# Interleave the rest of the mixer output projection with the last filler units, and start the cross-attention queries during its second half

A Trainium2 kernel in Tile, reviewed for correctness before it was run.

## The reference

~~~python
import jax, jax.numpy as jnp
from jax import lax
import numpy as np
D_MODEL = 1024
BATCH = 1
SEQ = 1024
DEPTH = 1
N_MEM = 256
D_MIX = D_MODEL
ML_HEADS = 4
ML_DH = D_MIX // 2 // ML_HEADS
ML_W = ML_HEADS * ML_DH
ML_CHUNK = 64
CONV_W = 4
FX_HEADS = 8
FX_DH = (D_MIX - ML_W) // FX_HEADS
FX_W = FX_HEADS * FX_DH
Q_BLOCK = 128
X_HEADS = 4
X_DH = D_MODEL // X_HEADS
D_FF = 4 * D_MODEL
EPS = 1e-6
IN_SIZES = (2 * ML_W, ML_W, ML_W, ML_HEADS, ML_HEADS, FX_W, FX_W, FX_W, FX_HEADS)
IN_COLS = 4 * ML_W + 2 * ML_HEADS + 3 * FX_W + FX_HEADS
kernel_name = "hymba_mlstm_fox_hybrid"
def rmsnorm(x, g):
    xf = x.astype(jnp.float32)
    y = xf * lax.rsqrt(jnp.mean(xf * xf, axis=-1, keepdims=True) + EPS)
    return (y * g.astype(jnp.float32)).astype(x.dtype)
def causal_conv(u, w, b):
    S = u.shape[1]
    up = jnp.pad(u, ((0, 0), (CONV_W - 1, 0), (0, 0)))
    out = b
    for j in range(CONV_W):
        out = out + up[:, j:j + S] * w[j]
    return out
def mlstm_chunkwise(q, k, v, ig, lf):
    B, S, H, dh = q.shape
    nc = S // ML_CHUNK
    k = k * (dh ** -0.5)
    def to_chunks(t):
        t = t.reshape((B, nc, ML_CHUNK) + t.shape[2:])
        return jnp.moveaxis(t, (1, 3), (0, 2))
    causal = jnp.tril(jnp.ones((ML_CHUNK, ML_CHUNK), dtype=bool))
    def body(carry, xs):
        C, n, m = carry
        qc, kc, vc, ic, fc = xs
        b = jnp.cumsum(fc, axis=-1)
        g = b[..., -1]
        dmat = b[..., :, None] - b[..., None, :] + ic[..., None, :]
        dmat = jnp.where(causal, dmat, -jnp.inf)
        m_inter = b + m[..., None]
        m_t = jnp.maximum(m_inter, jnp.max(dmat, axis=-1))
        scores = jnp.einsum('bhtd,bhsd->bhts', qc, kc) * jnp.exp(dmat - m_t[..., None])
        inter = jnp.exp(m_inter - m_t)
        num = (jnp.einsum('bhts,bhsd->bhtd', scores, vc)
               + inter[..., None] * jnp.einsum('bhed,bhtd->bhte', C, qc))
        den = scores.sum(-1) + inter * jnp.einsum('bhd,bhtd->bht', n, qc)
        h = num / jnp.maximum(jnp.abs(den), jnp.exp(-m_t))[..., None]
        a = g[..., None] - b + ic
        m_new = jnp.maximum(g + m, jnp.max(a, axis=-1))
        decay = jnp.exp(g + m - m_new)
        wa = jnp.exp(a - m_new[..., None])
        C_new = decay[..., None, None] * C + jnp.einsum('bhs,bhse,bhsd->bhed', wa, vc, kc)
        n_new = decay[..., None] * n + jnp.einsum('bhs,bhsd->bhd', wa, kc)
        return (C_new, n_new, m_new), h
    init = (jnp.zeros((B, H, dh, dh), jnp.float32), jnp.zeros((B, H, dh), jnp.float32),
            jnp.zeros((B, H), jnp.float32))
    _, hs = lax.scan(body, init, (to_chunks(q), to_chunks(k), to_chunks(v), to_chunks(ig), to_chunks(lf)))
    hs = jnp.moveaxis(hs, (0, 2), (1, 3))
    return hs.reshape(B, S, H, dh)
def forgetting_attention(q, k, v, lf):
    B, S, H, dh = q.shape
    nb = S // Q_BLOCK
    cT = jnp.cumsum(lf, axis=1).transpose(0, 2, 1)
    qb = q.reshape(B, nb, Q_BLOCK, H, dh).transpose(1, 0, 2, 3, 4)
    cb = cT.reshape(B, H, nb, Q_BLOCK).transpose(2, 0, 1, 3)
    kpos = jnp.arange(S)
    scale = dh ** -0.5
    def block(args):
        qi, ci, blk = args
        qpos = blk * Q_BLOCK + jnp.arange(Q_BLOCK)
        s = jnp.einsum('bqhd,bkhd->bhqk', qi, k, preferred_element_type=jnp.float32) * scale
        s = s + (ci[..., :, None] - cT[..., None, :])
        s = jnp.where(qpos[:, None] >= kpos[None, :], s, -jnp.inf)
        p = jax.nn.softmax(s, axis=-1)
        return jnp.einsum('bhqk,bkhd->bqhd', p.astype(v.dtype), v)
    out = lax.map(block, (qb, cb, jnp.arange(nb)))
    return out.transpose(1, 0, 2, 3, 4).reshape(B, S, H, dh)
def cross_attention(h, memn, w_q, w_kv, w_o):
    B, S, D = h.shape
    M = memn.shape[1]
    q = (h @ w_q).reshape(B, S, X_HEADS, X_DH)
    k, v = jnp.split(memn @ w_kv, 2, axis=-1)
    k = k.reshape(B, M, X_HEADS, X_DH)
    v = v.reshape(B, M, X_HEADS, X_DH)
    s = jnp.einsum('bqhd,bmhd->bhqm', q, k, preferred_element_type=jnp.float32) * (X_DH ** -0.5)
    p = jax.nn.softmax(s, axis=-1)
    o = jnp.einsum('bhqm,bmhd->bqhd', p.astype(v.dtype), v).reshape(B, S, D)
    return o @ w_o
def setup_inputs(seed: int = 0) -> dict:
    key = jax.random.key(seed)
    ks = jax.random.split(key, 24)
    f32 = jnp.float32
    def w(k, shape, fan_in):
        return jax.random.normal(k, shape, f32) * (fan_in ** -0.5)
    def gain(k, shape):
        return 1.0 + 0.1 * jax.random.normal(k, shape, f32)
    def small(k, shape):
        return 0.01 * jax.random.normal(k, shape, f32)
    return {
        "x": jax.random.normal(ks[0], (BATCH, SEQ, D_MODEL), f32),
        "mem": jax.random.normal(ks[1], (BATCH, N_MEM, D_MODEL), f32),
        "ln1": gain(ks[2], (DEPTH, D_MODEL)),
        "w_in": w(ks[3], (DEPTH, D_MODEL, IN_COLS), D_MODEL),
        "ml_conv_w": w(ks[4], (DEPTH, CONV_W, 2 * ML_W), CONV_W),
        "ml_conv_b": small(ks[5], (DEPTH, 2 * ML_W)),
        "ml_b_i": small(ks[6], (DEPTH, ML_HEADS)),
        "ml_b_f": 3.0 + 0.1 * jax.random.normal(ks[7], (DEPTH, ML_HEADS), f32),
        "ml_norm": gain(ks[8], (DEPTH, ML_W)),
        "fx_b_f": 3.0 + 0.1 * jax.random.normal(ks[9], (DEPTH, FX_HEADS), f32),
        "w_out": w(ks[10], (DEPTH, D_MIX, D_MODEL), D_MIX),
        "ln_x": gain(ks[11], (DEPTH, D_MODEL)),
        "ln_mem": gain(ks[12], (DEPTH, D_MODEL)),
        "w_xq": w(ks[13], (DEPTH, D_MODEL, D_MODEL), D_MODEL),
        "w_xkv": w(ks[14], (DEPTH, D_MODEL, 2 * D_MODEL), D_MODEL),
        "w_xo": w(ks[15], (DEPTH, D_MODEL, D_MODEL), D_MODEL),
        "ln2": gain(ks[16], (DEPTH, D_MODEL)),
        "w_ff1": w(ks[17], (DEPTH, D_MODEL, D_FF), D_MODEL),
        "w_ff2": w(ks[18], (DEPTH, D_FF, D_MODEL), D_FF),
        "ln_f": gain(ks[19], (D_MODEL,)),
    }
def reference(x, mem, ln1, w_in, ml_conv_w, ml_conv_b, ml_b_i, ml_b_f, ml_norm, fx_b_f, w_out,
              ln_x, ln_mem, w_xq, w_xkv, w_xo, ln2, w_ff1, w_ff2, ln_f):
    B, S, _ = x.shape
    splits = [int(v) for v in np.cumsum(IN_SIZES)[:-1]]
    for l in range(DEPTH):
        h = rmsnorm(x, ln1[l])
        z = h @ w_in[l]
        ml_qk, ml_v, ml_o, ml_i, ml_f, fx_q, fx_k, fx_v, fx_f = jnp.split(z, splits, axis=-1)
        ml_qk = jax.nn.silu(causal_conv(ml_qk, ml_conv_w[l], ml_conv_b[l]))
        mq, mk = jnp.split(ml_qk.astype(jnp.float32), 2, axis=-1)
        mq = mq.reshape(B, S, ML_HEADS, ML_DH)
        mk = mk.reshape(B, S, ML_HEADS, ML_DH)
        mv = ml_v.astype(jnp.float32).reshape(B, S, ML_HEADS, ML_DH)
        ig = ml_i.astype(jnp.float32) + ml_b_i[l].astype(jnp.float32)
        lf = jax.nn.log_sigmoid(ml_f.astype(jnp.float32) + ml_b_f[l].astype(jnp.float32))
        mh = mlstm_chunkwise(mq, mk, mv, ig, lf)
        mh = mh * lax.rsqrt(jnp.mean(mh * mh, axis=-1, keepdims=True) + EPS)
        mh = mh * ml_norm[l].astype(jnp.float32).reshape(ML_HEADS, ML_DH)
        ml_out = (mh.reshape(B, S, ML_W) * jax.nn.sigmoid(ml_o.astype(jnp.float32))).astype(x.dtype)
        fq = fx_q.reshape(B, S, FX_HEADS, FX_DH)
        fk = fx_k.reshape(B, S, FX_HEADS, FX_DH)
        fv = fx_v.reshape(B, S, FX_HEADS, FX_DH)
        flf = jax.nn.log_sigmoid(fx_f.astype(jnp.float32) + fx_b_f[l].astype(jnp.float32))
        fx_out = forgetting_attention(fq, fk, fv, flf).reshape(B, S, FX_W)
        x = x + jnp.concatenate([ml_out, fx_out], axis=-1) @ w_out[l]
        x = x + cross_attention(rmsnorm(x, ln_x[l]), rmsnorm(mem, ln_mem[l]), w_xq[l], w_xkv[l], w_xo[l])
        u = jax.nn.relu(rmsnorm(x, ln2[l]) @ w_ff1[l])
        x = x + (u * u) @ w_ff2[l]
    return rmsnorm(x, ln_f)
_drawn_inputs = setup_inputs
def setup_inputs(seed=0):
    import zlib
    import numpy as np
    out = dict(_drawn_inputs(seed))
    spreads = {}
    factors = {'ml_conv_b': 8.0,
     'ml_b_i': 64.0,
     'ml_b_f': 30.192,
     'fx_b_f': 31.696,
     'ln_x': 5.23,
     'ln_mem': 3.704}
    for name, (base, spread) in spreads.items():
        noise = np.random.default_rng([zlib.crc32(name.encode()), seed]).standard_normal(out[name].shape)
        drawn = base * np.exp(spread * noise) if base else spread * noise
        out[name] = __import__('jax').numpy.asarray(drawn.astype(out[name].dtype))
    for name, factor in factors.items():
        out[name] = (out[name] * factor).astype(out[name].dtype)
    return out
~~~

## The kernel before

This version passed the check below.

Parts that the change does not touch are left out, as marked.

~~~python
from contextlib import ExitStack, contextmanager
import numpy as np
import concourse.bass as bass
import concourse.tile as tile
from concourse import mybir
from concourse._compat import with_exitstack
F32 = mybir.dt.float32
F32R = mybir.dt.float32r
AF = mybir.ActivationFunctionType
ALU = mybir.AluOpType
PSUM = bass.MemoryType.PSUM
DRAM = bass.MemoryType.DRAM
COMPUTE = (mybir.EngineType.PE, mybir.EngineType.Activation, mybir.EngineType.DVE, mybir.EngineType.Pool)
P = 128
T = 1024
TH = 512
D = 1024
KT = D // P
NM = 256
MLH = 4
FXH = 8
FXD = 64
XH = 4
DFF = 4096
KX = 1
CA, CB = {0: (2, 2), 1: (1, 2), 2: (1, 4)}[KX]
EPS = 1e-6
BIG = 1e30
# ... lines 29 to 35 left out
def hybrid_layer(ctx: ExitStack, tc: tile.TileContext, a: dict, out: bass.AP):
    nc = tc.nc
    v, s, g = nc.vector, nc.scalar, nc.gpsimd
    pool = ctx.enter_context(tc.tile_pool(name="sb", bufs=1))
    psum = ctx.enter_context(tc.tile_pool(name="ps", bufs=1, space=PSUM))
    dram = ctx.enter_context(tc.tile_pool(name="dr", bufs=1, space=DRAM))
# ... lines 42 to 45 left out
    def sb(tag, shape, bufs, dt=F32):
        return pool.tile(shape, dt, tag=tag, name=name(tag), bufs=bufs)
    def act(dt=F32R):
        return sb("act", [P, 8, TH], 7, dt)
    def quarters(dt=F32):
        t = act(dt).rearrange("p (i a) b -> p i (a b)", i=4)
        return [t[:, i] for i in range(4)]
    BUFS = dict(a=1, b=2, c=2, d=2, e=2, f=2, p=2, y=1)
# ... lines 54 to 62 left out
    PBUFS = dict(sc=3, mm=1, m2=1, tp=2, ov=1)
    def ps_tile(tag):
        return psum.tile([P, 512], F32, tag=tag, name=name(tag), bufs=PBUFS[tag])
# ... lines 66 to 72 left out
    banks = ["mm", "tp", "m2", "tp"]
    def mm():
        tag = banks[turn[0] % len(banks)]
        turn[0] += 1
        return ps_tile(tag)
    def const(n, shape, dt=F32):
        return pool.tile(shape, dt, tag=n, name=n, bufs=1)
# ... lines 80 to 98 left out
    vec = const("vec", [P, a["vec"].shape[1]])
    def split(hi, lo, src, scale=None):
        if scale is None:
            s.activation(hi, src, AF.Copy)
# ... lines 103 to 109 left out
    def in_order(engines=COMPUTE):
# ... lines 111 to 114 left out
        for i in traced[start:]:
            if i.engine not in engines:
                continue
            if i.engine in last_of:
                tc.add_manual_dep(
# ... lines 120 to 124 left out
            last_of[i.engine] = i.name
    def rotate(*tags):
        spare[tags] = spare.get(tags, -1) + 1
        return w2(tags[spare[tags] % len(tags)])
    def weights(src, n=1024):
        return weight_parts(weight_load(src, n))
    last_raw = []
# ... lines 132 to 135 left out
    def weight_parts(raw):
# ... lines 137 to 140 left out
        return hi, lo
    def mm3(ps, w, x, first, last, more=False):
        nc.tensor.matmul(ps, w[1], x[0], start=first, stop=False, skip_group_check=more)
        nc.tensor.matmul(ps, w[0], x[1], start=False, stop=False, skip_group_check=more)
        nc.tensor.matmul(ps, w[0], x[0], start=False, stop=last, skip_group_check=more)
    def both(pair, f):
        return f(pair[0]), f(pair[1])
    def rsqrt_guess(out_, sums, scale, n, over=None):
        var = col("var", n)
        if over is None:
# ... lines 151 to 170 left out
    def sum_cols(ps, src, n):
        for t in range(n):
            nc.tensor.matmul(ps[:, t : t + 1], src[:, t * P : (t + 1) * P], ones, start=True, stop=True)
    def square_sum(acc, x, first, by=s, add=v):
        sq = acc if first else w2("c")[:, : x.shape[-1]]
        if by is s:
# ... lines 177 to 179 left out
        if not first:
            add.tensor_tensor(out=acc, in0=sq, in1=acc, op=ALU.add)
    def rsqrt_sums(acc, r, nt, parts=1, bank=None, over=None, how=rsqrt_cols):
        ps = (bank or ov_)()
        for t in range(nt):
# ... lines 185 to 188 left out
    rowd = dram.tile([4, T], F32, name="rowd")
    def to_row(dst, cols, n, at, bank=None):
        ps = (bank or ov_)()
        nc.tensor.transpose(ps[:n, :P], cols, ident)
# ... lines 193 to 197 left out
    rcol = const("rcol", [P, 8])
    def proj(w, x, tiles, kn=KT, order=None, into=None):
        wv = both(w, lambda t: t.rearrange("p (k c) -> p k c", k=kn))
        for half, n in order or [(hf, n) for n in range(tiles) for hf in range(2)]:
# ... lines 202 to 205 left out
    VEC = {}
# ... lines 207 to 210 left out
    kxd = dram.tile([XH, P, 2, 2, NM], F32, name="kxd")
    vxd = dram.tile([XH, P, 2, 2, NM], F32, name="vxd")
    hmd = dram.tile([P, 2, KT, NM], F32, name="hmd")
# ... lines 214 to 262 left out
    GC = 16
    WV = 256 + GC
# ... lines 265 to 288 left out
    GW = 12
# ... lines 290 to 359 left out
    rows = dram.tile([MLH, T], F32, name="rows")
    left = dram.tile([MLH, TH], F32, name="left")
    gcol = const("gcol", [P, 8, MLH])
    emc = const("emc", [P, 8, MLH])
    decay = dram.tile([2, 2, GW, T], F32, name="decay")
# ... lines 365 to 462 left out
    mix = dram.tile([2, 2, P, KT, TH], F32, name="mix")
    facd = dram.tile([MLH, T], F32, name="facd")
# ... lines 465 to 532 left out
    fqk = dram.tile([2, 2, 4, P, T], F32, name="fqk")
# ... lines 534 to 542 left out
    fvd = dram.tile([FXH, P, 8, 2 * FXD], F32, name="fvd")
# ... lines 544 to 718 left out
    x1d = dram.tile([P, KT, TH], F32, name="x1d")
# ... lines 720 to 731 left out
    def rest_ahead():
        for hf in range(2):
            mix_fx.append(act().rearrange("p (e k) c -> p e k c", e=2))
        return [(mix_fx[hf][:, p_, k], mix[hf, p_, :, MLH + KX + k]) for hf in range(2) for k in range(KT - MLH - KX - 1) for p_ in range(2)]
    def rest_last(hf):
        k = KT - MLH - KX - 1
        for p_ in range(2):
            load(mix_fx[hf][:, p_, k].bitcast(F32), mix[hf, p_, :, MLH + KX + k])
        return [(mix_fx[hf][:, 0, k], mix_fx[hf][:, 1, k]) for k in range(k + 1)]
    late = []
    def key_unit(n):
        def run(ws):
            w = both(ws[0], lambda t: t.rearrange("p (k c) -> p k c", k=KT))
            ps = mm()
            for k in range(KT):
                mm3(ps[:, :NM], both(w, lambda t: t[:, k]), (hm[:, 0, k], hm[:, 1, k]), k == 0, k == KT - 1)
                yield 1.5, k == KT - 1, lambda: sink(ps)
        def sink(ps):
            t = rotate("p", "a").rearrange("p (e c) -> p e c", e=2)
            v.tensor_tensor(out=t[:, 1], in0=ps[:, :NM], in1=row_m, op=ALU.mult)
            def store():
# ... lines 753 to 756 left out
    def value_unit(hd):
        def run(ws):
            ws = [both(w, lambda t: t.rearrange("p (k c) -> p k c", k=4)) for w in ws]
            for t in range(2):
                ps = mm()[:, :NM]
                for k in range(KT):
                    x = (hm[:, 0, k, t * P : (t + 1) * P], hm[:, 1, k, t * P : (t + 1) * P])
                    mm3(ps, x, both(ws[k // 4], lambda z: z[:, k % 4]), k == 0, k == KT - 1)
                    yield 1.5, k == KT - 1, lambda: sink(t, ps)
        def sink(t, ps):
            o = rotate("p", "a").bitcast(F32R).rearrange("p (e c) -> p e c", e=2)
            split(o[:, 0], o[:, 1], ps, rcol_m[:, t : t + 1])
            load(vxd[hd, :, t], o.bitcast(F32))
        return [a["w_xv"][hd, i] for i in range(2)], run
    def out_unit(hf, n):
        def run(ws):
            x = kept[:, n]
            if hf:
                x = rotate("p", "b", "a", "p", "b")
                load(x, a["x"][:, n, TH:])
            w = both(ws[0], lambda t: t.rearrange("p (k c) -> p k c", k=MLH + KX))
            ps = mm()
            for k in range(MLH + KX):
                mm3(ps, both(w, lambda t: t[:, k]), mixes[hf][k], k == 0, k == MLH + KX - 1)
                yield 3.0, k == MLH + KX - 1, lambda: sink(x, ps)
        def sink(x, ps):
            v.tensor_tensor(out=x, in0=ps, in1=x, op=ALU.add)
# ... lines 784 to 789 left out
    units += [out_unit(hf, n) for hf in range(2) for n in range(KT)]
    sources = [(u, src) for u, (srcs, _) in enumerate(units) for src in srcs]
    raws_, cuts_, halves, asked, slots = [], {}, [0], [], [0]
    SETTLE = 4
    def raw_load():
        n = len(raws_)
        if n < len(sources):
            src = sources[n][1]
            raw = sb("wr", [P, 1024], 2)[:, : src.shape[-1]]
            last_raw[:] = [load(raw, src)]
            raws_.append(raw)
            asked.append(slots[0])
    def cut_half():
        n, e = divmod(halves[0], 2)
        raw = raws_[n]
        c = raw.shape[-1]
        if e == 0:
            cuts_.setdefault(sources[n][0], []).append(tuple(sb(t, [P, 1024], 3, F32R)[:, :c] for t in ("wh", "wl")))
        hi, lo = cuts_[sources[n][0]][-1]
        c = slice(e * c // 2, (e + 1) * c // 2)
        s.activation(hi[:, c], raw[:, c], AF.Copy)
        if e:
            v.tensor_tensor(out=lo[:, c], in0=raw[:, c], in1=hi[:, c].bitcast(F32), op=ALU.subtract)
        else:
            m = c.stop // 2
            for q in (slice(0, m), slice(m, c.stop)):
                g.tensor_tensor(out=lo[:, q], in0=raw[:, q], in1=hi[:, q].bitcast(F32), op=ALU.subtract)
        halves[0] += 1
        if e:
            raw_load()
    def cut_for(u, most=99):
        while most and halves[0] < 2 * len(sources) and sources[halves[0] // 2][0] <= u:
            cut_half()
            most -= 1
    now = [0]
    def filler():
        for u, (srcs, run) in enumerate(units):
            now[0] = u
            cut_for(u)
            yield from run(cuts_.pop(u))
    parts, steps_, fill = score_parts(), value_steps(), filler()
    scored, exped, adds, ended = [], [], [], []
    spent = [0.0]
    LAG, LEAD_ = 2, 13
    stores, topped = [], []
    def slot(values, until):
        with in_order(COMPUTE + (mybir.EngineType.SP,) * (values or not until)):
            todo_ = late[:]
            late.clear()
            closing = bool(ended)
            sums = []
            while ended:
                sums.append(fx_close(*ended[0]))
                hd, hf, _ = ended.pop(0)
                if hd % 2:
                    stores.append((hd, hf, True))
            x = next(steps_, None) if values else None
            if x:
                x.turn()
            mask()
            while adds and not closing and len(adds) >= (LAG if x else 1):
                y = adds.pop(0)
                y.add()
                if y.last:
# ... lines 854 to 868 left out
            while exped:
                exped.pop(0).scale()
            exped.extend(t for t, e in exps if e == len(t.parts) - 1)
            fx_step()
            part = next(parts, None)
            if part:
                part[0].score(part[1])
                scored.append(part)
            late.extend(filter(None, [f() for f in todo_]))
            if stores and stores[0][2]:
                stores[0] = (*stores[0][:2], False)
            elif stores:
                fx_store(*stores.pop(0)[:2])
            while spent[0] < until:
                step = next(fill, None)
                if step is None:
                    break
                spent[0] += step[0]
                if step[1]:
                    late.append(step[2])
                    break
            n, e = divmod(halves[0], 2)
            if until and n < len(sources) and slots[0] >= asked[n] + SETTLE and (e or sum(u >= now[0] for u, _ in sources[:n]) < 3):
                cut_half()
            slots[0] += 1
        return x
    fx_load(0)
    fx_load(1)
    while coming:
        fx_step()
    for i in range(LEAD_):
        slot(False, 0)
        if i in (1, 11):
            next(closing, None)
    token_major(a["w_fv"], fv_sink, between={4: lambda: next(closing, None)})
    hm = act().rearrange("p a b -> p (a b)").rearrange("p (e k c) -> p e k c", e=2, k=KT)
    kept = act(F32)
    coming.extend((kept[:, n : n + 2], a["x"][:, n : n + 2, :TH]) for n in range(0, KT, 2))
    operands = mix_ahead(0)
    for hd, more in ((2, operands[:4]), (3, operands[4:8]), (4, operands[8:])):
        extra[hd].extend(more)
    load(hm.bitcast(F32), hmd)
    banks[:] = ["mm", "m2"]
    raw_load()
    raw_load()
    RATE, DELAY = 3.6, 3
    n = 0
    while slot(True, max(n - DELAY, 0) * RATE):
        n += 1
        if n == 2:
            cut_for(0)
    while adds or late or ended or stores:
        n += 1
        slot(False, (n - DELAY) * RATE)
    for step in fill:
        n, e = divmod(halves[0], 2)
        if n < len(sources) and (e or sum(u >= now[0] for u, _ in sources[:n]) < 3):
            cut_half()
        if step[1]:
            (step[2]() or (lambda: None))()
    banks[:] = ["mm", "tp", "m2", "tp"]
    mix_fx = [rest_last(hf) for hf in range(2)]
    x1e = dram.tile([P, KT, TH], F32, name="x1e")
    one, two = (act(), act()), (act(), act())
    second_acc = [w2("b") for _ in range(2)]
    mix_done = []
    near, far = slice(0, 4), slice(4, 8)
    def flat2(t, k0):
        return t[:, k0 : k0 + 2].rearrange("p a b -> p (a b)")
    QR = {i: both(p_, lambda t: t[:, c]) for i, p_, c in ((1, one, near), (2, one, far), (5, two, near), (3, two, far))}
    def eight():
        t = w4(), w4()
        return [t[k // 2][:, k % 2 * TH : k % 2 * TH + TH] for k in range(4)], t
    (third_q, third_w), (fourth_q, fourth_w) = eight(), eight()
    def full_sink(n, hf, ps):
        t = rotate("p", "d", "e")
        gain = vec[:, VEC["ln_x"] + n :][:, 0:1]
        if hf:
            with tc.issue_after(last_raw[0].ins):
                load(t, x1d[:, n])
            v.tensor_tensor(out=t, in0=ps, in1=t, op=ALU.add)
        else:
            v.tensor_tensor(out=t, in0=ps, in1=kept[:, n], op=ALU.add)
        done = load((x1e, x1d)[hf][:, n], t)
        square_sum(second_acc[hf], t, n == 0, add=g)
        k = n % 4
        if hf == 0:
            s.activation(kept[:, n], t, AF.Copy, scale=gain)
            split(one[0][:, n], one[1][:, n], kept[:, n])
        elif n < 4:
            s.activation(third_q[k], t, AF.Copy, scale=gain)
            g.tensor_tensor(out=kept[:, k], in0=third_q[k], in1=kept[:, k], op=ALU.subtract)
            split(two[0][:, k], two[1][:, k], kept[:, k])
        else:
            split(two[0][:, n], two[1][:, n], t, gain)
            for x in (kept[:, k], third_q[k]):
                v.scalar_tensor_tensor(out=x, in0=t, scalar=gain, in1=x, op0=ALU.mult, op1=ALU.subtract)
            g.tensor_tensor(out=fourth_q[k], in0=kept[:, n], in1=kept[:, k], op=ALU.subtract)
        if hf == 1 and n == KT - 3:
            mix_done.append(done)
    def cut_right(i, xs_):
        t = act()
        QR[i] = t[:, near], t[:, far]
        for e in range(2):
            split(*both(QR[i], lambda z: z[:, 2 * e : 2 * e + 2].rearrange("p a b -> p (a b)")), xs_[e])
    def row_second(hf):
        at = slice(hf * TH, hf * TH + TH)
        to_row(row[:, at], rcol[:, 4 * hf : 4 * hf + 4], 4, rowd[2:3, at])
    raw_q, left_q = {}, {}
    def query_left(c, group):
        if group == 0:
            rs = [z4()[:, :1024] if c == 0 else sb("wr", [P, 1024], 2) for _ in range(2)]
            for e, r_ in enumerate(rs):
                load(r_, a["w_xq"][2 * c + e])
            raw_q[c] = rs
        r1, r2 = raw_q[c]
        a11, a12, a21, a22 = r1[:, :TH], r1[:, TH:], r2[:, :TH], r2[:, TH:]
        hi, lo = (sb(t, [P, 1024], 3, F32R) for t in ("wh", "wl"))
        split(hi, lo, r2 if group == 1 else r1)
        if group == 0:
            h22, l22 = (w2(t, dt=F32R) for t in ("ay", "ff", "bc", "bc")[c])
            split(h22, l22, a22)
            left_q[c, 4] = both((h22, l22), lambda t: t.rearrange("p (k c) -> p k c", k=4))
            for o, x, y, op in ((a11, a11, a21, ALU.subtract), (a21, a21, a22, ALU.add), (a22, a22, a11, ALU.subtract), (a12, a12, a22, ALU.subtract)):
                g.tensor_tensor(out=o, in0=x, in1=y, op=op)
        for e in range(2):
            left_q[c, ((1, 2), (5, 6), (7, 3))[group][e]] = both((hi, lo), lambda t: t[:, e * TH : e * TH + TH].rearrange("p (k c) -> p k c", k=4))
    qs_ = {}
    held_q = {}
    def query(c, i):
        u = held_q.setdefault(c, {})
        at_ = {1: "a", 2: "a", 5: "c", 3: "c", 6: "b", 7: "b", 4: "b"}[i]
        if i in (1, 5, 6):
            u[at_] = ps_tile({"a": ("sc", "sc", "mm", "mm"), "c": ("sc", "ov", "m2", "m2"), "b": ("mm", "m2", "sc", "sc")}[at_][c])
        ps = u[at_]
        l, r = left_q.pop((c, i)), QR[i]
        for k in range(4):
            mm3(ps, both(l, lambda t: t[:, k]), both(r, lambda t: t[:, k]), i in (1, 5, 6) and k == 0, k == 3, True)
        add = lambda o, x: v.tensor_tensor(out=o, in0=ps, in1=x, op=ALU.add)
        def sink(kk, hf, x):
            t = w4(dt=F32R)
            qs_[c, hf, kk] = t[:, :TH], t[:, TH:]
            split(t[:, :TH], t[:, TH:], x, 1.0 / 16.0)
        if i == 1:
            u["p"] = w2("p")
            s.activation(u["p"], ps, AF.Copy)
        elif i == 2:
            sink(0, 0, ps)
        elif i == 5:
            u["22"] = w2("e" if c < 2 else "f")
            add(u["22"], u["p"])
        elif i in (6, 3) and "12" not in u:
            u["12"] = w2("d" if c < 2 else "f")
            add(u["12"], u["p"])
        elif i in (6, 3):
            add(u["12"], u["12"])
            sink(0, 1, u["12"])
        elif i == 7:
            add(u["22"], u["22"])
            sink(1, 1, u["22"])
        elif i == 4:
            add(u["p"], u["p"])
            sink(1, 0, u["p"])
            del held_q[c]
    def out_rest():
        kn = KT - MLH - KX
        for n in range(KT):
            if n % CB == 0:
                w = both(weights(a["w_out_b"][n // CB], kn * CB * P), lambda t: t.rearrange("p (k c) -> p k c", k=kn))
            if n == KT - 3:
                query_left(0, 0)
            if n == KT - 1:
                query_left(1, 0)
                query(0, 1)
            at_ = n % CB * P
            for hf in range(2):
                ps = mm()
                for k in range(kn):
                    mm3(ps, both(w, lambda t: t[:, k, at_ : at_ + P]), mix_fx[hf][k], k == 0, k == kn - 1)
                full_sink(n, hf, ps)
    out_rest()
    osd = dram.tile([2, 2, P, KT, TH], F32, name="osd")
    kvs = {}
    def memory_load(hd, e, tag):
        x = w4(dt=F32R) if tag == "w4" else sb(tag, [P, 1024], 3, F32R)
        with tc.issue_after(mix_done[0].ins):
            load(x.bitcast(F32), (kxd, vxd)[e][hd].rearrange("p k e c -> p (k e c)"))
        kvs[hd, e] = x.rearrange("p (k e c) -> p e k c", e=2, k=2)
    def cross(hd, hf):
        kx = kvs[hd, 0]
        q = [qs_.pop((hd, hf, kk)) for kk in range(2)]
        pr = z4()[:, :T].rearrange("p (i c) -> p i c", i=4)
        den, rden, mxc = col("den", 4), col("rden", 4), col("mx", 4)
        sps = [sc().rearrange("p (i c) -> p i c", i=2) for _ in range(2)]
        for i in range(4):
            sp = sps[i // 2]
            for kk in range(2):
                mm3(sp[:, i % 2], both(q[kk], lambda z: z[:, i * P : (i + 1) * P]), (kx[:, 0, kk], kx[:, 1, kk]), kk == 0, kk == 1)
            if i % 2:
                v.tensor_reduce(out=mxc[:, i - 1 : i + 1], in_=sp, axis=mybir.AxisListType.X, op=ALU.max, negate=True)
                v.tensor_tensor(out=mxc[:, i - 1 : i + 1], in0=mxc[:, i - 1 : i + 1], in1=rcol[:, 4 * hf + i - 1 : 4 * hf + i + 1], op=ALU.mult)
        for i in range(4):
            s.activation(pr[:, i], sps[i // 2][:, i % 2], AF.Exp, bias=mxc[:, i : i + 1], scale=rcol[:, 4 * hf + i : 4 * hf + i + 1], accum_out=den[:, i : i + 1])
        v.reciprocal(rden, den)
        for i in range(4):
            g.tensor_scalar(out=pr[:, i], in0=pr[:, i], scalar1=rden[:, i : i + 1], scalar2=1.0, op0=ALU.mult, op1=ALU.mult)
        yield
        pts = [(w2("d", dt=F32R), w2("e", dt=F32R)) for _ in range(2)]
        for m in range(2):
            ps = tp()
            for i in range(4):
                nc.tensor.transpose(ps[:, i * P : (i + 1) * P], pr[:, i, m * P : (m + 1) * P], ident)
            split(*pts[m], ps)
        yield
        vx = kvs[hd, 1]
        for kk in range(2):
            n = 2 * hd + kk
            ov = ov_()
            for m in range(2):
                mm3(ov, both((vx[:, 0], vx[:, 1]), lambda z: z[:, m, kk * P : (kk + 1) * P]), pts[m], m == 0, m == 1)
            if hd < XH - 1:
                o = rotate("a", "y").bitcast(F32R), rotate("b", "c").bitcast(F32R)
            else:
                o = both(os_[hf], lambda t: t[:, n])
# ... lines 1093 to 1097 left out
    x2d = dram.tile([P, KT // 2, 2, 2, TH], F32, name="x2d")
    ys, free = [[], []], []
    def y_next(hf):
        if not free:
            n = len(ys[0]) + len(ys[1])
            if n < 10:
                x = w4()
                free.extend((x[:, :TH], x[:, TH:]))
            else:
                free.append(w2("def"[(n - 10) % 3]))
        ys[hf].append(free.pop(0))
    NB = 8
    ORDER = ("11", "t1", "t3", "t2", "21", "t4", "22")
    right = [dram.tile([7, P, 2, 2, TH], F32, name=f"right{b}") for b in range(NB - 1)]
    plain = dram.tile([4, P, 2, 2, TH], F32, name="plain")
    cycle = ("sc", "mm", "tp", "sc", "m2", "tp", "sc", "ov")
    def bank():
        turn[0] += 1
        return ps_tile(cycle[turn[0] % 8])
    def sub(out_, x, y, by=v):
        by.tensor_tensor(out=out_, in0=x, in1=y, op=ALU.subtract)
    def h_tile():
        t = act()
        return t[:, 0:4], t[:, 4:8]
    H = {}
# ... lines 1123 to 1129 left out
    def left_up(p_, group):
# ... lines 1131 to 1133 left out
        x11, x12, x21, x22 = r1[:, :TH], r1[:, TH:], r2[:, :TH], r2[:, TH:]
        hi, lo = (sb(t, [P, 1024], 3, F32R) for t in ("wh", "wl"))
        if group < 2:
            split(hi, lo, (r1, r2)[group])
        else:
            for c, x in ((slice(0, TH), x12), (slice(TH, 2 * TH), thirds.pop(p_))):
                split(hi[:, c], lo[:, c], x)
        if group == 0:
# ... lines 1142 to 1155 left out
    RIGHTS = {1: "11", 2: "21", 5: "t1", 6: "t2", 3: "22", 7: "t3", 4: "t4"}
    NP = len(todo)
# ... lines 1158 to 1162 left out
    GROUP = {1: 0, 2: 0, 5: 1, 6: 1, 7: 2, 3: 2}
# ... lines 1164 to 1168 left out
    LEAD = 5
    def prepare(at):
        while prep and first[prep[0]] <= at + LEAD:
            left_up(*prep.pop(0))
    def cut_h(c, hf, ks=range(4)):
        k0 = 4 if c in ("21", "22", "t4") else 0
# ... lines 1175 to 1179 left out
    def xo_sink(n, hf, ps):
# ... lines 1181 to 1184 left out
        if n == 0:
            accs.append(w2("b"))
        square_sum(accs[hf], t, n == 0)
        y_next(hf)
        v.scalar_tensor_tensor(out=ys[hf][n], in0=t, scalar=vec[:, VEC["ln2"] + n : VEC["ln2"] + n + 1], in1=row[:, hf * TH : hf * TH + TH], op0=ALU.mult, op1=ALU.mult)
    def norm_factors(hf):
        ps = bank()
        sum_cols(ps[:, 0:4], accs[hf], 4)
        c = slice(4 * hf, 4 * hf + 4)
        v.tensor_scalar(out=inv[:, c], in0=ps[:, 0:4], scalar1=1.0 / D, scalar2=EPS, op0=ALU.mult, op1=ALU.add)
        for _ in range(2):
            v.tensor_tensor(out=inv[:, c], in0=inv[:, c], in1=rcol[:, c], op=ALU.mult)
    def first_close(n, ps):
        xo_sink(n, 0, ps)
        c = "21" if n > 3 else "11"
        if n % 4 == 0:
            H[c] = h_tile()
        cut_h(c, 0, (n % 4,))
    def first_half(n):
        for _, _, ps in proj(weights(a["w_xo"][n]), os_, 1, order=[(0, 0)]):
            first_close(n, ps)
    os_ = []
    def os_load(hf, ks):
        if len(os_) == hf:
            os_.append((act(), act()))
        for e in range(2):
            load(os_[hf][e][:, ks].bitcast(F32), osd[hf, e, :, ks])
    begun_xo = []
    def begin_xo(n):
        w = both(weights(a["w_xo"][n]), lambda t: t.rearrange("p (k c) -> p k c", k=KT))
        ps = ps_tile(("mm", "m2", "sc")[n])
        part_xo(w, ps, range(6))
        begun_xo.append((w, ps))
    def part_xo(w, ps, ks):
        for k in ks:
            mm3(ps, both(w, lambda t: t[:, k]), both(os_[0], lambda t: t[:, k]), k == 0, k == KT - 1)
    def end_xo(n):
        part_xo(*begun_xo[n], range(6, KT))
        first_close(n, begun_xo[n][1])
    C = lambda *x: [(query, x_) for x_ in x]
    L = lambda c, i: (query_left, (c, i))
    parts_x = {}
    def X(hd, hf):
        def run():
            next(parts_x.setdefault((hd, hf), cross(hd, hf)))
        return run, ()
    O = lambda f, *x: (f, x)
    K = lambda hd, e, tag: O(memory_load, hd, e, tag)
    plan = [
        *C((1, 1), (0, 2)), O(cut_right, 6, [flat2(kept, 0), flat2(kept, 2)]), O(cut_right, 7, third_w), *C((1, 2)), L(0, 1), O(rsqrt_sums, second_acc[0], rcol[:, 0:4], 4),
        *C((0, 5)), L(1, 1), O(cut_right, 4, fourth_w), *C((1, 5)), L(0, 2), O(rsqrt_sums, second_acc[1], rcol[:, 4:8], 4), *C((0, 6)), K(0, 0, "wh"), *C((1, 6), (0, 3)), K(0, 1, "wl"), *C((0, 7)), L(1, 2), *C((0, 4)),
        X(0, 1), *C((1, 3)), L(2, 0), *C((1, 7)), X(0, 0), X(0, 1), *C((1, 4)), X(0, 1), L(2, 1), K(1, 0, "wh"), K(1, 1, "wl"), *C((2, 1)), X(0, 0), X(1, 1), L(2, 2), *C((2, 5)), X(0, 0),
        O(row_second, 0), *C((2, 2)), X(1, 1), X(1, 0), *C((2, 6)), L(3, 0), X(1, 1), *C((2, 3)), X(1, 0), O(row_second, 1), K(2, 0, "wh"), K(2, 1, "wl"), *C((2, 7)), L(3, 1), X(1, 0), *C((2, 4), (3, 1)),
        X(2, 1), L(3, 2), *C((3, 2)), O(os_load, 0, slice(0, 4)), *C((3, 5)), X(2, 1), X(2, 0), *C((3, 3)), O(os_load, 1, slice(0, 4)), K(3, 0, "w4"), X(2, 1), *C((3, 6)), X(2, 0), *C((3, 7)), X(2, 0),
        O(os_load, 0, slice(4, 6)), *C((3, 4)), X(3, 1), K(3, 1, "w4"), O(begin_xo, 0), X(3, 0), O(os_load, 1, slice(4, 6)), O(begin_xo, 1), X(3, 1), O(begin_xo, 2), X(3, 0), X(3, 1), X(3, 0),
        O(end_xo, 0), O(end_xo, 1), O(end_xo, 2),
    ]
    for f, x in plan:
        f(*x)
    for c in parts_x.values():
        for _ in c:
            pass
    for n in range(3, KT):
        first_half(n)
    H.update({c: h_tile() for c in ("t1", "t2")})
    for n in range(KT):
        w = weights(a["w_xo"][n])
        if n == 1:
            norm_factors(0)
        if n in (1, 7):
            left_up(*prep.pop(0))
        for _, _, ps in proj(w, os_, 1, order=[(1, 0)]):
            xo_sink(n, 1, ps)
        k = n % 4
        sub(ys[0][k], ys[1][n], ys[0][k])
        cut_h("t2" if n > 3 else "t1", 0, (k,))
    H.update({c: h_tile() for c in ("22", "t3", "t4")})
    parts = [[ys[hf][4 * i + k] for k in range(4)] for i in range(2) for hf in range(2)]
    def third(k):
        y12, y22 = parts[1][k], parts[3][k]
        sub(y12, y22, y12)
        cut_h("t3", 1, (k,))
    def fourth(k):
        y11, y21 = parts[0][k], parts[2][k]
        sub(y21, y21, y11)
        cut_h("t4", 0, (k,))
    rest = [lambda k=k: cut_h("22", 1, (k,)) for k in range(4)] + [lambda k=k: third(k) for k in range(4)] + [lambda k=k: fourth(k) for k in range(4)]
    def squared(x, y):
        s.activation(x, y, AF.Relu)
        s.activation(x, x, AF.Square)
    unused = []
    class Pair:
        def __init__(self, p_):
# ... lines 1278 to 1281 left out
        def run(self, i, l):
            r = H[RIGHTS[i]]
            at_ = {1: "a", 2: "a", 5: "c", 3: "c", 6: "b", 7: "b", 4: "b"}[i]
            if i in (1, 5, 6):
                setattr(self, at_, bank())
            ps = getattr(self, at_)
            for k in range(4):
                mm3(ps, both(l, lambda t: t[:, k]), both(r, lambda t: t[:, k]), i in (1, 5, 6) and k == 0, k == 3, True)
            u = self.u
            if i == 1:
                self.p1 = w2("p") if self.p_ > 1 else row[:, TH * (self.p_ % 2) :][:, :TH]
                s.activation(self.p1, ps, AF.Copy)
            elif i == 2:
                u["11"] = rotate("a", "y") if self.p_ > 1 else w2("p")
                squared(u["11"], ps)
            elif i == 5:
                if self.p_ == NP - 1:
                    u["22"] = unused.pop()
                else:
                    t = w4()
# ... lines 1302 to 1304 left out
                self.add(u["22"], ps, self.p1)
            elif i in (6, 3):
                if "12" not in u:
                    u["12"] = w2("f")
                    self.add(u["12"], ps, self.p1)
                else:
                    self.add(u["12"], ps, u["12"])
                    squared(u["12"], u["12"])
            elif i == 7:
                self.add(u["22"], ps, u["22"])
                squared(u["22"], u["22"])
            elif i == 4:
                u["21"] = self.p1
                self.add(u["21"], ps, u["21"])
# ... lines 1319 to 1324 left out
    def put_right(b, k, pair, last):
        u, t1, t = pair.u, pair.t1, pair.t
        u11, u12, u22 = (u[c] for c in ("11", "12", "22"))
        to = lambda c: [right[b][ORDER.index(c), :, p_, k] for p_ in range(2)]
        def one():
            sub(t1, u12, u11)
            load(to("11")[1], u11)
        def two():
            x = w4()
            t[2], t[4] = x[:, :TH], x[:, TH:]
# ... lines 1335 to 1340 left out
        if last:
            return [four, lambda: put(to("t2"), t[2]), lambda: put(to("t4"), t[4])]
        return [one, two, lambda: put(to("t3"), u12), lambda: put(to("22"), u22)]
    def put_plain(k, pair):
        f = lambda i, hf: lambda: put([plain[2 * i + k, :, p_, hf] for p_ in range(2)], pair.u[f"{i + 1}{hf + 1}"])
        return [f(i, hf) for hf in range(2) for i in range(2)]
    after = [None]
    def left(src):
        q = sb("wr", [P, 1024], 2)
# ... lines 1350 to 1353 left out
        s1, s2, s3, s4 = (sums[:, i] for i in range(4))
        for o, x, y, op in ((s1, q21, q22, ALU.add), (s2, s1, q11, ALU.subtract), (s3, q11, q21, ALU.subtract), (s4, s2, q12, ALU.subtract)):
            g.tensor_tensor(out=o, in0=x, in1=y, op=op)
        hq, lq = (w4(dt=F32R)[:, :768].rearrange("p (q c) -> p q c", q=3) for _ in range(2))
        split(hq, lq, q[:, 1:])
        hs, ls = (sb(t, [P, 1024], 3, F32R).rearrange("p (q c) -> p q c", q=4) for t in ("wh", "wl"))
        split(hs, ls, sums)
        f = lambda hi, lo, i: both((hi, lo), lambda t: t[:, i].rearrange("p (k c) -> p k c", k=2))
# ... lines 1362 to 1364 left out
    def stretch(n):
# ... lines 1366 to 1369 left out
        else:
            t = held.pop()
            v.tensor_tensor(out=t, in0=t, in1=row, op=ALU.mult)
            load(x, t)
    turn[0] = 1
    pairs = {}
    later = []
    for at, (p_, i) in enumerate(jobs):
        prepare(at)
        for _ in range(2 if at < 2 else 1):
            if rest and at:
                rest.pop(0)()
        if at == 6:
            norm_factors(1)
        if at == 30:
            to_row(row, inv, 8, rowd[3:4], bank)
        if at > 33 and at % 8 in (2, 1) and stretches:
            stretch(stretches[0])
            if at % 8 == 1:
                stretches.pop(0)
        if at == len(jobs) - 3:
            lefts = left(a["w_ff2q"][0, 0])
        for _ in range(2 if len(later) > 5 else 1):
            if later:
                later.pop(0)()
        pair = pairs.setdefault(p_, Pair(p_))
        pair.run(i, cuts.pop((p_, i)))
        b, k = todo[p_][:2]
        if i in (7, 4) and b < NB - 1:
            later += put_right(b, k, pair, i == 4)
        elif i == 4:
            later += put_plain(k, pair)
        if i == 4:
# ... lines 1403 to 1405 left out
    SEVEN = (1, 5, 7, 6, 2, 4, 3)
    def rights(b, at):
        t = act()
        n = min(2, 7 - at)
        for e in range(n):
# ... lines 1411 to 1417 left out
    def split_whole():
        while whole:
            hi, lo = whole.pop(0)
            split(hi, lo, lo.bitcast(F32))
    x2 = []
    def x2_load(m):
        if m % 2 == 0:
            x2.append(act(F32).rearrange("p (m i h) c -> p m i h c", m=2, i=2))
        load(x2[m // 2][:, m % 2], x2d[:, m])
    steps = [(b, m) for b in range(NB - 1) for m in range(4)]
# ... lines 1428 to 1574 left out
def kernel(**inputs):
# ... lines 1576 to 1579 left out
    aps = {n: nc.dram_tensor(n, x.shape, mybir.dt.from_np(x.dtype), kind="ExternalInput").ap() for n, x in arrays.items()}
    out = nc.dram_tensor("out", [P, KT, T], F32, kind="ExternalOutput").ap()
# ... lines 1582 to 1587 left out
~~~

## The change

The change removes the serial stretch after forgetting attention. First-half tiles of the remaining output projection now run between the last filler units, and the second-half tiles run afterwards with the first Strassen query products placed among them. The squared-sum accumulators move into the idle `row` tile. The `two` operand and the fourth right-hand combination are made later, which frees working slots for the overlap.

~~~diff
--- before.py
+++ after.py
@@ -919,39 +919,33 @@
             cut_for(0)
     while adds or late or ended or stores:
         n += 1
         slot(False, (n - DELAY) * RATE)
-    for step in fill:
-        n, e = divmod(halves[0], 2)
-        if n < len(sources) and (e or sum(u >= now[0] for u, _ in sources[:n]) < 3):
-            cut_half()
-        if step[1]:
-            (step[2]() or (lambda: None))()
     banks[:] = ["mm", "tp", "m2", "tp"]
     mix_fx = [rest_last(hf) for hf in range(2)]
     x1e = dram.tile([P, KT, TH], F32, name="x1e")
-    one, two = (act(), act()), (act(), act())
-    second_acc = [w2("b") for _ in range(2)]
+    one, two = (act(), act()), []
+    second_acc = [row[:, :TH], row[:, TH:]]
     mix_done = []
     near, far = slice(0, 4), slice(4, 8)
     def flat2(t, k0):
         return t[:, k0 : k0 + 2].rearrange("p a b -> p (a b)")
-    QR = {i: both(p_, lambda t: t[:, c]) for i, p_, c in ((1, one, near), (2, one, far), (5, two, near), (3, two, far))}
+    QR = {i: both(p_, lambda t: t[:, c]) for i, p_, c in ((1, one, near), (2, one, far))}
     def eight():
         t = w4(), w4()
         return [t[k // 2][:, k % 2 * TH : k % 2 * TH + TH] for k in range(4)], t
-    (third_q, third_w), (fourth_q, fourth_w) = eight(), eight()
+    third_q, third_w = eight()
     def full_sink(n, hf, ps):
-        t = rotate("p", "d", "e")
+        t = rotate("d", "e", "b") if hf else rotate("d", "e")
         gain = vec[:, VEC["ln_x"] + n :][:, 0:1]
         if hf:
             with tc.issue_after(last_raw[0].ins):
                 load(t, x1d[:, n])
             v.tensor_tensor(out=t, in0=ps, in1=t, op=ALU.add)
         else:
             v.tensor_tensor(out=t, in0=ps, in1=kept[:, n], op=ALU.add)
         done = load((x1e, x1d)[hf][:, n], t)
-        square_sum(second_acc[hf], t, n == 0, add=g)
+        square_sum(second_acc[hf], t, n == 0)
         k = n % 4
         if hf == 0:
             s.activation(kept[:, n], t, AF.Copy, scale=gain)
             split(one[0][:, n], one[1][:, n], kept[:, n])
@@ -962,16 +956,20 @@
         else:
             split(two[0][:, n], two[1][:, n], t, gain)
             for x in (kept[:, k], third_q[k]):
                 v.scalar_tensor_tensor(out=x, in0=t, scalar=gain, in1=x, op0=ALU.mult, op1=ALU.subtract)
-            g.tensor_tensor(out=fourth_q[k], in0=kept[:, n], in1=kept[:, k], op=ALU.subtract)
         if hf == 1 and n == KT - 3:
             mix_done.append(done)
     def cut_right(i, xs_):
         t = act()
         QR[i] = t[:, near], t[:, far]
         for e in range(2):
             split(*both(QR[i], lambda z: z[:, 2 * e : 2 * e + 2].rearrange("p a b -> p (a b)")), xs_[e])
+    def cut_fourth():
+        xs, ws = eight()
+        for e in range(2):
+            g.tensor_tensor(out=ws[e], in0=flat2(kept, 4 + 2 * e), in1=flat2(kept, 2 * e), op=ALU.subtract)
+        cut_right(4, ws)
     def row_second(hf):
         at = slice(hf * TH, hf * TH + TH)
         to_row(row[:, at], rcol[:, 4 * hf : 4 * hf + 4], 4, rowd[2:3, at])
     raw_q, left_q = {}, {}
@@ -1029,25 +1027,48 @@
         elif i == 4:
             add(u["p"], u["p"])
             sink(1, 0, u["p"])
             del held_q[c]
-    def out_rest():
-        kn = KT - MLH - KX
-        for n in range(KT):
-            if n % CB == 0:
-                w = both(weights(a["w_out_b"][n // CB], kn * CB * P), lambda t: t.rearrange("p (k c) -> p k c", k=kn))
-            if n == KT - 3:
-                query_left(0, 0)
-            if n == KT - 1:
-                query_left(1, 0)
-                query(0, 1)
-            at_ = n % CB * P
-            for hf in range(2):
-                ps = mm()
-                for k in range(kn):
-                    mm3(ps, both(w, lambda t: t[:, k, at_ : at_ + P]), mix_fx[hf][k], k == 0, k == kn - 1)
-                full_sink(n, hf, ps)
-    out_rest()
+    kn = KT - MLH - KX
+    def rest_weights(j):
+        return both(weights(a["w_out_b"][j], kn * CB * P), lambda t: t.rearrange("p (k c) -> p k c", k=kn))
+    def rest_tile(w, n, hf):
+        ps = mm()
+        for k in range(kn):
+            mm3(ps, both(w, lambda t: t[:, k, n % CB * P : n % CB * P + P]), mix_fx[hf][k], k == 0, k == kn - 1)
+        full_sink(n, hf, ps)
+    groups = list(range(KT // CB))
+    over, w_b = 0, None
+    for step in fill:
+        n, e = divmod(halves[0], 2)
+        if n < len(sources) and (e or sum(u >= now[0] for u, _ in sources[:n]) < (2 if over else 3)):
+            cut_half()
+        if step[1]:
+            (step[2]() or (lambda: None))()
+            over += 1
+            if w_b:
+                for e in range(CB):
+                    rest_tile(w_b, groups[0] * CB + e, 0)
+                groups.pop(0)
+            w_b = rest_weights(groups[0]) if groups and over > 1 else None
+    for j in groups:
+        w_b = w_b or rest_weights(j)
+        for e in range(CB):
+            rest_tile(w_b, j * CB + e, 0)
+        w_b = None
+    two[:] = act(), act()
+    QR.update({i: both(two, lambda t: t[:, c]) for i, c in ((5, near), (3, far))})
+    query_left(0, 0)
+    for j in range(KT // CB):
+        w_b = rest_weights(j)
+        for e in range(CB):
+            if e and j == 3:
+                query(0, 2)
+            elif e and j:
+                query(j - 1, 1)
+            rest_tile(w_b, j * CB + e, 1)
+        if j == 0:
+            query_left(1, 0)
     osd = dram.tile([2, 2, P, KT, TH], F32, name="osd")
     kvs = {}
     def memory_load(hd, e, tag):
         x = w4(dt=F32R) if tag == "w4" else sb(tag, [P, 1024], 3, F32R)
@@ -1230,10 +1251,10 @@
         return run, ()
     O = lambda f, *x: (f, x)
     K = lambda hd, e, tag: O(memory_load, hd, e, tag)
     plan = [
-        *C((1, 1), (0, 2)), O(cut_right, 6, [flat2(kept, 0), flat2(kept, 2)]), O(cut_right, 7, third_w), *C((1, 2)), L(0, 1), O(rsqrt_sums, second_acc[0], rcol[:, 0:4], 4),
-        *C((0, 5)), L(1, 1), O(cut_right, 4, fourth_w), *C((1, 5)), L(0, 2), O(rsqrt_sums, second_acc[1], rcol[:, 4:8], 4), *C((0, 6)), K(0, 0, "wh"), *C((1, 6), (0, 3)), K(0, 1, "wl"), *C((0, 7)), L(1, 2), *C((0, 4)),
+        O(cut_right, 6, [flat2(kept, 0), flat2(kept, 2)]), O(cut_right, 7, third_w), *C((1, 2)), L(0, 1),
+        *C((0, 5)), L(1, 1), O(cut_fourth), *C((1, 5)), L(0, 2), O(rsqrt_sums, second_acc[1], rcol[:, 4:8], 4), *C((0, 6)), K(0, 0, "wh"), *C((1, 6), (0, 3)), K(0, 1, "wl"), *C((0, 7)), L(1, 2), *C((0, 4)),
         X(0, 1), *C((1, 3)), L(2, 0), *C((1, 7)), X(0, 0), X(0, 1), *C((1, 4)), X(0, 1), L(2, 1), K(1, 0, "wh"), K(1, 1, "wl"), *C((2, 1)), X(0, 0), X(1, 1), L(2, 2), *C((2, 5)), X(0, 0),
         O(row_second, 0), *C((2, 2)), X(1, 1), X(1, 0), *C((2, 6)), L(3, 0), X(1, 1), *C((2, 3)), X(1, 0), O(row_second, 1), K(2, 0, "wh"), K(2, 1, "wl"), *C((2, 7)), L(3, 1), X(1, 0), *C((2, 4), (3, 1)),
         X(2, 1), L(3, 2), *C((3, 2)), O(os_load, 0, slice(0, 4)), *C((3, 5)), X(2, 1), X(2, 0), *C((3, 3)), O(os_load, 1, slice(0, 4)), K(3, 0, "w4"), X(2, 1), *C((3, 6)), X(2, 0), *C((3, 7)), X(2, 0),
         O(os_load, 0, slice(4, 6)), *C((3, 4)), X(3, 1), K(3, 1, "w4"), O(begin_xo, 0), X(3, 0), O(os_load, 1, slice(4, 6)), O(begin_xo, 1), X(3, 1), O(begin_xo, 2), X(3, 0), X(3, 1), X(3, 0),
~~~

## The check

The check is the build for the chip, then a run in the instruction-level simulator with its race detector on. The run must end, and the outputs must be finite and agree with the reference within bounds. The ways it can end:

A. it passes
B. a data race: two accesses to the same memory (SBUF, PSUM or DRAM) that nothing orders, a PSUM bank conflict among them
C. a semaphore race: a wait that different increments can meet, or an increment or clear that is not ordered with a wait and can change what the wait sees
D. deadlock or hang: instructions wait on each other for ever, whether the build finds the cycle, the simulator stops, or the run times out
E. NaN or inf turns up in an output or on the way
F. wrong values: finite, but they differ from the reference by more than the check allows
G. a read of memory that was never written or still holds another tile's data, or an access out of bounds
H. the build refuses the kernel: no space, an operand or instruction that the hardware rules do not allow, or a check of the builder such as low-precision accumulation
I. the chip stops the program with an error

## The review, before the run

**Weight staging, tag `wr`, 2 slots (least trusted).** `raw_load` takes `sb("wr", [P, 1024], 2)`. `query_left` takes two more for every `c` other than 0: `z4()[:, :1024] if c == 0 else sb("wr", [P, 1024], 2)`. The body of `weight_load` is not shown. It almost certainly uses the same tag, because the special case for `c == 0` existed so that a later `weights(...)` could still find a slot.

In the old `out_rest`, `query_left(1, 0)` came at `n == KT - 1`, after the last `weights` call at n = 6. Now it is called under `if j == 0`, and `rest_weights(1)`, `(2)` and `(3)` follow.

- `raw_q[1] = rs` keeps both `wr` tiles in use. Group 1 reads `r2` and group 2 reads `r1`, in `L(1, 1)` and `L(1, 2)` of the plan, after the whole loop.
- First-write order on `wr` is rest 0, r1, r2, rest 1. With two slots, rest 1 must wait for r1 or r2 to be released.
- That release needs `L(1, 1)` or `L(1, 2)`, which first write new `wh`/`wl` tiles. Tiles of one tag are first written in code order, so these come after the `wh` of rest 1, which needs the raw of rest 1. The cycle closes.
- Reordering does not help. `L(0, 1)` stands before them in `wh` and feeds `query(0, 5)`. That reads the near half of `two`, which is complete only after the second-half tiles of j = 0 and j = 1, and those of j = 1 need rest 1.

**The same tag in the filler tail.** `raw_load` keeps two uncut raws ahead until the sources run out.

- Assume 96 value steps (8 heads × 12) and units of 8×12, 4×24 and 16×15. At 3.6 per slot about 345 of 432 is spent, so unit 22 of 0..27 is current.
- Unit 24 is then the last one cut. With `over` at 1 the limit of 2 stops the cut of 25.
- At `over == 2`, `rest_weights(groups[0])` asks for a third `wr` while raws 25 and 26 wait. The cut of 25 comes later in code and follows the rest tile in `wh`. This is a second likely cycle, though it depends on hidden step counts.

**Normalization factors.** The plan dropped `O(rsqrt_sums, second_acc[0], rcol[:, 0:4], 4)` and no new line replaces it. Only `rcol[:, 4:8]` is refreshed. `cross(hd, 0)` and `row_second(0)` would read older contents of `rcol[:, 0:4]`, presumably the first norm's. With `ln_x` and `ln_mem` enlarged, score spread is near 19, so a wrong scale visibly changes the softmax. If the build got through, this would give wrong finite values in the first 512 tokens. The FFN normalization divides out its own `rcol`, so it would not repair this.

**Checked and found sound.**

- `act`, 7 slots: `mix_fx` 2, `kept` 1, `one` 2 and `two` 2 make 7. In the tail `mixes[1]` stands in place of `two`. `cut_right(6)` and `cut_right(7)` take the `mix_fx` slots, and `cut_fourth` frees `kept` before its own `act` is written.
- `wh`/`wl`, 3 slots in the second loop: query (0,0), query (1,0) and one rest tile fit, if `wr` could supply them.
- `second_acc` in `row`: the sums finish before `row_second` overwrites each half. Tile orders these accesses.
- `cut_fourth` computes the same `kept[4:8] - kept[0:4]` from final values. Its operands are [128, 1024].
- `x1d` and `kept`: if the tail starts at unit 22, all first-half `out_unit` sinks precede the first-half rest tiles. The rest loads follow the stores drained by the slot loop.
- PSUM: each unit's bank is drained by its sink before `rest_tile` takes another. The query products placed in the second loop use `sc` tiles. Tile supplies the semaphores, so no manual count is at risk.
- `w2("p")`: `full_sink` no longer rotates through it, so the two held `u["p"]` tiles fit its two slots.

The `wr` cycle shows at build, before any values are produced, so it precedes the numeric fault.

Chances: A 3%, B 1%, C 1%, D 69%, E 1%, F 21%, G 2%, H 2%, I 0%.

Forecast: D

## The result

The version deadlocked.

~~~text
DeadlockException: Deadlock detected!
Tile z4_1313_7086 (needed by I-7088, InstDMACopy from kernel.py::980) is waiting for a slot of tag 'z4' of pool 'sb' (bufs=2); all of that tag's slots are held by z4_1109_6144, z4_1312_7085.
Tile wr_1260_6806 (needed by I-6807, InstDMACopy from kernel.py::134) is waiting for a slot of tag 'wr' of pool 'sb' (bufs=2); all of that tag's slots are held by wr_1246_6730, wr_1257_6776.
If the tiles on a line above must be live at the same time, raise bufs= for their tag or give some of them another tag.
  line 1603, in kernel: with tile.TileContext(nc, schedule_with_timeline_sim=True) as tc:
~~~

## The repair

A later version passed the same check. Against the failing version:

~~~diff
--- before.py
+++ after.py
@@ -1024,19 +1024,21 @@
         elif i == 7:
             add(u["22"], u["22"])
             sink(1, 1, u["22"])
         elif i == 4:
             add(u["p"], u["p"])
             sink(1, 0, u["p"])
             del held_q[c]
     kn = KT - MLH - KX
     def rest_weights(j):
-        return both(weights(a["w_out_b"][j], kn * CB * P), lambda t: t.rearrange("p (k c) -> p k c", k=kn))
+        raw = w4()[:, : kn * CB * P]
+        last_raw[:] = [load(raw, a["w_out_b"][j])]
+        return both(weight_parts(raw), lambda t: t.rearrange("p (k c) -> p k c", k=kn))
     def rest_tile(w, n, hf):
         ps = mm()
         for k in range(kn):
             mm3(ps, both(w, lambda t: t[:, k, n % CB * P : n % CB * P + P]), mix_fx[hf][k], k == 0, k == kn - 1)
         full_sink(n, hf, ps)
     groups = list(range(KT // CB))
     over, w_b = 0, None
     for step in fill:
         n, e = divmod(halves[0], 2)
@@ -1049,18 +1051,19 @@
                 for e in range(CB):
                     rest_tile(w_b, groups[0] * CB + e, 0)
                 groups.pop(0)
             w_b = rest_weights(groups[0]) if groups and over > 1 else None
     for j in groups:
         w_b = w_b or rest_weights(j)
         for e in range(CB):
             rest_tile(w_b, j * CB + e, 0)
         w_b = None
+    rsqrt_sums(second_acc[0], rcol[:, 0:4], 4)
     two[:] = act(), act()
     QR.update({i: both(two, lambda t: t[:, c]) for i, c in ((5, near), (3, far))})
     query_left(0, 0)
     for j in range(KT // CB):
         w_b = rest_weights(j)
         for e in range(CB):
             if e and j == 3:
                 query(0, 2)
             elif e and j:
~~~

## Which parts matter

Each of these was run through the same check:

- only the part of the repair at lines 1033 to 1033 (from `return both(weights(a["w_out_b"][j], kn * CB * P), lambda t: t.rearran`) of the failing version: passed the check
- only the part of the repair at lines 1058 to 1058 (from `two[:] = act(), act()`) of the failing version: deadlocked, as before

## Why

**Where the waiters stand in code.** The tool places the `wr` waiter, `wr_1260_6806`, at `kernel.py::134`, which lies between `last_raw = []` and `def weight_parts(raw):`, in the body of `weight_load`. So the staged weights of `weights(...)` use tag `wr`, the same tag as `raw = sb("wr", [P, 1024], 2)` in `raw_load`. Line 980 is `load(r_, a["w_xq"][2 * c + e])`. The tag `z4` there means `c == 0`, that is `query_left(0, 0)`. The tile numbers rise in code order, so 1260 was created before 1312 and 1313. The `wr` wait therefore belongs to a `rest_weights` call before `query_left(0, 0)`.

**Which call.** Only two numbers lie between `wr_1257` and `wr_1260`. Every later `rest_weights` call before `query_left(0, 0)` directly follows two `rest_tile` calls, each of which makes a PSUM tile and a rotated work tile. If work tiles are numbered as `sb` numbers its own, only the first call fits: `w_b = rest_weights(groups[0]) if groups and over > 1 else None` at `over == 2`.

**The holders.** `raw_load` runs twice at the start and once more after each completed cut, so two raws stay staged until the sources run out. Both `wr` slots are then taken. Once `over` is 1, the limit `(2 if over else 3)` lets only the current output unit and the next one be cut. The two raws behind them are still uncut when the rest weights ask for a third slot.

**The cycle.** In code order come the two raw loads, then the rest load, then the cuts of those two raws.
- The rest load waits for one raw to be released.
- A raw is released only when `cut_half` has read it, and that cut first writes new `wh` and `wl` tiles.
- Tiles of one tag are first written in code order, and the rest weights' `wh` and `wl` come earlier.
- Those are written from the rest raw, which has no slot.

**The `z4` line.** `z4_1312` and `z4_1313` are the two raws of `query_left(0, 0)`. The older `z4_1109` still holds the other slot. With the repair at line 1033 alone, `query_left(0, 0)` still takes two `z4` tiles and the check passes. So this wait depends on the first and is not a fault of its own.

**The repair.** Line 1033 decides: `raw = w4()[:, : kn * CB * P]` moves the rest weights off `wr`, and this part alone passed. It is a cure. The filler raws and the rest weights no longer compete, and no slot count was raised. `last_raw[:] = [load(raw, a["w_out_b"][j])]` keeps `last_raw` current for `full_sink`'s `issue_after`.

The other part, `rsqrt_sums(second_acc[0], rcol[:, 0:4], 4)`, has nothing to do with the deadlock; alone it deadlocked as before. It restores a step that the change had dropped from the plan. The check passed without it.

**Not settled.**
- What `z4_1109` holds, and which of its accesses was stuck.
- Why the check accepts `rcol[:, 0:4]` without that refresh.
- Whether the second loop, with `query_left(1, 0)` holding two `wr` tiles before `rest_weights(1)`, would also have deadlocked. By reading it would; not run on its own. The `w4` change removes that conflict too.

## On a chip

No program reached the chip: the tool message comes from the build, which could not assign slots. If such waits were issued anyway, the engines would wait for ever; the Trainium skill, in "Debugging Trainium Hangs", lists an unsatisfiable set of dependencies or semaphore waits among the usual causes of a kernel hang.

## The review in hindsight

The forecast of D was right, and the deciding step was counting users of `wr` against its two slots and closing the loop through the first-write order of `wh`. The inference that `weight_load` uses tag `wr` is borne out by `kernel.py::134`.

The ranking did not match the tool message, though by reading both cycles are real. The review gave least trust to the second loop, with `query_left(1, 0)` ahead of `rest_weights(1)`. The cycle the tool reports is the one it put second: "At `over == 2`, `rest_weights(groups[0])` asks for a third `wr` while raws 25 and 26 wait." It held that cycle to be dependent on hidden step counts. The code shows it for any tail with enough units left: `raw_load` refills after every cut, and the limit of 2 leaves two raws uncut. The exact unit numbers are not needed.

The numeric claim went further than the code supports: "a wrong scale visibly changes the softmax". The dropped `rsqrt_sums` call is real and the repair restores it. However, line 1033 alone, without that call, passed the check. How far the stale factor differs from the right one, and what bound the check sets, were not worked out, so 21% for F rested on an unmeasured size.

## What to carry to other kernels

When work is moved into a loop that prefetches, count the slots that the prefetcher keeps filled at that point; another user of a tag whose slots the prefetcher holds must wait until one of them is released. Then follow the release of each holder through the other tags: here the raws could be freed only by writing `wh` tiles that come after the new user's own. Giving the new user another tag removed the cycle without raising any slot count. When a plan is rearranged, also list every call that was dropped, because a passing check did not reveal the lost `rsqrt_sums`.
